# A change to a kernel

A Trainium2 kernel in raw Bass. Each change is traced through the code before it is run; then its result is given, and at the end why.

## The inputs

From the reference program:

~~~python
D_MODEL = 1024
BATCH = 1
SEQ = 256
DEPTH = 2
HEAD_DIM = 64
N_HEADS_A = 8
N_HEADS_B = 8
D_ATTN = (N_HEADS_A + N_HEADS_B) * HEAD_DIM
D_ATTN_IN = 3 * D_ATTN + N_HEADS_B
MOBA_BLOCK = 256
MOBA_TOPK = 3
MOBA_QCHUNK = 32
FOX_QBLOCK = 128
REL_BUCKETS = 32
REL_MAX_DIST = 128
SGU_CHUNK = 128
SGU_GROUPS = 8
SGU_WIDTH = D_MODEL
D_FF = 2816
PLE_DIM = 256
N_EVEN = (DEPTH + 1) // 2
N_ODD = DEPTH // 2
DN_ALPHA = (2.0 * DEPTH) ** 0.25
DN_BETA = (8.0 * DEPTH) ** -0.25
LN_EPS = 1e-5
NEG_INF = -1e30
kernel_name = "hybrid_moba_fox_gmlp_macaron_deepnorm"
_drawn_inputs = setup_inputs
def setup_inputs(seed: int = 0) -> dict:
    key = jax.random.key(seed)
    ks = jax.random.split(key, 20)
    D = D_MODEL
    def nrm(k, shape, s):
        return jax.random.normal(k, shape, jnp.float32) * s
    return {
        "x": nrm(ks[0], (BATCH, SEQ, D), 1.0),
        "p": nrm(ks[1], (DEPTH, BATCH, SEQ, PLE_DIM), 1.0),
        "ln_g": 1.0 + nrm(ks[2], (DEPTH, 3, D), 0.02),
        "ln_b": nrm(ks[3], (DEPTH, 3, D), 0.02),
        "ffn_w_gate": nrm(ks[4], (DEPTH, 2, D, D_FF), D ** -0.5),
        "ffn_w_up": nrm(ks[5], (DEPTH, 2, D, D_FF), D ** -0.5),
        "ffn_w_down": nrm(ks[6], (DEPTH, 2, D_FF, D), DN_BETA * D_FF ** -0.5),
        "attn_w_in": nrm(ks[7], (N_EVEN, D, D_ATTN_IN), D ** -0.5),
        "attn_b_f": jax.random.uniform(ks[8], (N_EVEN, N_HEADS_B), jnp.float32, 2.0, 6.0),
        "attn_w_out": nrm(ks[9], (N_EVEN, D_ATTN, D), DN_BETA * D_ATTN ** -0.5),
        "rel_bias": nrm(ks[10], (REL_BUCKETS, N_HEADS_A), 0.5),
        "sgu_w_in": nrm(ks[11], (N_ODD, D, 2 * SGU_WIDTH), D ** -0.5),
        "sgu_b_in": nrm(ks[12], (N_ODD, 2 * SGU_WIDTH), 0.02),
        "sgu_ln_g": 1.0 + nrm(ks[13], (N_ODD, SGU_WIDTH), 0.02),
        "sgu_ln_b": nrm(ks[14], (N_ODD, SGU_WIDTH), 0.02),
        "sgu_w_s": nrm(ks[15], (N_ODD, SGU_GROUPS, SGU_CHUNK, SGU_CHUNK), SGU_CHUNK ** -0.5),
        "sgu_b_s": 1.0 + nrm(ks[16], (N_ODD, SGU_GROUPS, SGU_CHUNK), 0.1),
        "sgu_w_out": nrm(ks[17], (N_ODD, SGU_WIDTH, D), DN_BETA * SGU_WIDTH ** -0.5),
        "ple_w_proj": nrm(ks[18], (DEPTH, PLE_DIM, D), PLE_DIM ** -0.5),
        "ple_w_gate": nrm(ks[19], (DEPTH, D, D), D ** -0.5),
    }
def setup_inputs(seed=0):
    import zlib
    import numpy as np
    out = dict(_drawn_inputs(seed))
    spreads = {}
    factors = {'rel_bias': 3.184, 'sgu_b_in': 8.0, 'sgu_ln_g': 8.0, 'sgu_ln_b': 8.0, 'sgu_b_s': 2.843}
    for name, (base, spread) in spreads.items():
        noise = np.random.default_rng([zlib.crc32(name.encode()), seed]).standard_normal(out[name].shape)
        drawn = base * np.exp(spread * noise) if base else spread * noise
        out[name] = __import__('jax').numpy.asarray(drawn.astype(out[name].dtype))
    for name, factor in factors.items():
        out[name] = (out[name] * factor).astype(out[name].dtype)
    return out
~~~

## The kernel

This version passes the check below. Parts that the changes do not touch are left out, as marked.

~~~python
import math
from contextlib import ExitStack
import numpy as np
import concourse.bass as bass
from concourse import mybir
F32 = mybir.dt.float32
F32R = mybir.dt.float32r
ALU = mybir.AluOpType
ACT = mybir.ActivationFunctionType
AXX = mybir.AxisListType.X
P = 128
D = 1024
S = 256
HALVES = S // P
KB = D // P
FF = 2816
FC = 256
NCH = FF // FC
HD = 64
HEADS = 8
PLE = 256
DEPTH = 2
LO_ROW = 32
C_ROWS = HD + LO_ROW + HEADS
ALPHA = (2.0 * DEPTH) ** 0.25
EPS = 1e-5
WARM = 7
NEG = -1e30
SCALE = HD ** -0.5
BUCKETS = 32
PHASES = [("ffn", 0, 0), ("attn", 0, 1), ("ffn", 0, 2), ("ple", 0, 0),
          ("ffn", 1, 0), ("sgu", 1, 1), ("ffn", 1, 2), ("ple", 1, 0)]
SGU_ORDER = [2, 3, 0, 1]
PAIR = [(0, 0), (1, 0), (0, 1), (1, 1)]
ATTN_ORDER = [
# ... lines 36 to 46 left out
PROJ_AT = HEADS + 3
# ... lines 48 to 62 left out
        for key, bank in banks:
# ... lines 64 to 66 left out
P_PHASE = 6
def p_use(k, c, h):
    return 1 if k == P_PHASE and c >= 2 - h else 0
# ... lines 70 to 85 left out
def build(nc, bucket_onehot, x_in, p_in, ln_g, ln_b, w_gate, w_up, w_down, attn_w_in, attn_b_f, attn_w_out,
          rel_bias, sgu_w_in, sgu_b_in, sgu_ln_g, sgu_ln_b, sgu_w_s, sgu_b_s, sgu_w_out, ple_w_proj,
          ple_w_gate, out):
    bases, total = phase_bases()
# ... lines 90 to 93 left out
    def g_used(m):
        return 2 * m + 3 if isinstance(m, int) and m in pair_firsts else 2 * m + 2
    bias_rows = nc.dram_tensor("bias_rows", (HEADS, 512), F32, kind="Internal").ap()
    with ExitStack() as ctx:
        def sb(name, shape, dt=F32, where=ctx):
            return where.enter_context(nc.sbuf_tensor(name, shape, dt))
        def sem(name):
            return ctx.enter_context(nc.semaphore(name))
# ... lines 102 to 104 left out
        g_hi = sb("g_hi", [P, 2, KB, 512], F32R)
        g_lo = sb("g_lo", [P, 2, KB, 512], F32R)
        x_tok = sb("x_tok", [P, HALVES, D])
        t_tok = sb("t_tok", [P, HALVES, D])
        xT_hi = sb("xT_hi", [P, KB, S], F32R)
        xT_lo = sb("xT_lo", [P, KB, S], F32R)
        stage = sb("stage", [P, HALVES, 512])
# ... lines 112 to 147 left out
        proj0 = bias_tab[:, :].rearrange("p (h j n) -> p h j n", h=2, j=2)
# ... lines 149 to 165 left out
        acc = [ctx.enter_context(nc.psum_tensor(f"acc{h}", [P, 2, 512], F32)) for h in range(2)]
        gu = [ctx.enter_context(nc.psum_tensor(f"gu{h}", [P, 512], F32)) for h in range(2)]
        tp = [ctx.enter_context(nc.psum_tensor(f"tp{h}", [P, 512], F32)) for h in range(2)]
# ... lines 169 to 174 left out
        g_done = sem("g_done")
# ... lines 176 to 178 left out
        tp_full = [sem("tp_full0"), sem("tp_full1")]
        tp_hi = [sem("tp_hi0"), sem("tp_hi1")]
        tp_taken = [sem("tp_taken0"), sem("tp_taken1")]
        act_done = sem("act_done")
        tok_ready = sem("tok_ready")
        acc_read = sem("acc_read")
        x_loaded, p_loaded = [sem("x_loaded0"), sem("x_loaded1")], sem("p_loaded")
        ln_loaded = sem("ln_loaded")
        var_ready, rstd_ready = sem("var_ready"), sem("rstd_ready")
        step = sem("step")
        const_ready, pool_step = sem("const_ready"), sem("pool_step")
        bias_in, bias_mm, bias_sb, bias_st, bias_ld = (
            sem("bias_in"), sem("bias_mm"), sem("bias_sb"), sem("bias_st"), sem("bias_ld"))
        f_loaded, f_hi, f_split, f_mm, f_exp, f_arg, f_ln, f_cum = (
            sem("f_loaded"), sem("f_hi"), sem("f_split"), sem("f_mm"), sem("f_exp"),
            sem("f_arg"), sem("f_ln"), sem("f_cum"))
        s_full, s_taken, p_ready, pv_done = sem("s_full"), sem("s_taken"), sem("p_ready"), sem("pv_done")
        o_turned, o_hi, o_split = sem("o_turned"), sem("o_hi"), sem("o_split")
        proj_full, proj_taken = sem("proj_full"), sem("proj_taken")
        out_high_front, out_front_done, ple_front_done = (
            sem("out_high_front"), sem("out_front_done"), sem("ple_front_done"))
        ws_loaded, vn_ready, mix_done, sgu_bias_ld, ws_raw = (
            sem("ws_loaded"), sem("vn_ready"), sem("mix_done"), sem("sgu_bias_ld"),
            sem("ws_raw"))
        ws_turned, ws_taken = sem("ws_turned"), sem("ws_taken")
        rows_loaded = sem("rows_loaded")
        out_done = sem("out_done")
        block = ctx.enter_context(nc.Block())
        def g_source(k, c, part):
            kind, i, s = PHASES[k]
            rows = slice(4 * part, 4 * part + 4)
            if kind == "ffn":
                cols = bass.DynSlice(c * FC, FC)
                gate = w_gate[i, s // 2].rearrange("(b p) n -> p b n", p=P)[:, rows, cols]
                up = w_up[i, s // 2].rearrange("(b p) n -> p b n", p=P)[:, rows, cols]
                return [(slice(0, 4), slice(0, FC), gate), (slice(0, 4), slice(FC, 2 * FC), up)]
            if kind == "attn":
                if c == 6:
                    v = ple_w_proj[0].rearrange("(b p) (j n) -> p b j n", p=P, n=512)[:, part]
                    return [(slice(j, j + 1), slice(0, 512), v[:, j:j + 1]) for j in range(2)]
                w, c = (attn_w_in[0], c) if c < 6 else (attn_w_out[0], c - 7)
            elif kind == "sgu":
                w, c = (sgu_w_in[0], SGU_ORDER[c]) if c < 4 else (sgu_w_out[0], c - 4)
            else:
                w = ple_w_gate[i]
            v = w.rearrange("(b p) n -> p b n", p=P)[:, rows, 512 * c:512 * c + 512]
            return [(slice(0, 2), slice(0, 512), v[:, 0:2]), (slice(2, 4), slice(0, 512), v[:, 2:4])]
        @block.sync
        def _(sp):
            def load_half(n, k, c, part):
                raw, loaded, split = ((rawA, raw_a, split_a), (rawB, raw_b, split_b))[part]
                if isinstance(n, int) and n == 1:
                    sp.wait_ge(split_q, 2 * part + 2)
                else:
                    sp.wait_ge(split, n - 1)
                for b, cols, src in g_source(k, c, part):
                    sp.dma_start(raw[:, b, cols], src).then_inc(loaded, 16)
            def load_d(m, src):
                if not (isinstance(m, int) and m == 0):
                    sp.wait_ge(split_d, m)
                sp.dma_start(rawD[:, :, :], src).then_inc(raw_d, 16)
            def load_x(h):
                sp.dma_start(x_tok[:, h, :], x_in[0, h * P:(h + 1) * P, :]).then_inc(x_loaded[h], 16)
            load_x(0)
            for quarter in range(4):
                part, ks = quarter // 2, slice(2 * (quarter % 2), 2 * (quarter % 2) + 2)
                if quarter == 3:
                    load_x(1)
                for b, cols, src in g_source(0, 0, part):
                    sp.dma_start((rawA, rawB)[part][:, ks, cols], src[:, ks]).then_inc(raw_q[quarter], 16)
            for k, (kind, i, s) in enumerate(PHASES):
                g0, d0 = bases[k]["g"], bases[k]["d"]
                chunks = {"ffn": NCH, "attn": 9, "sgu": 6, "ple": 2}[kind]
                def load_next(c, part):
                    if c + 1 < chunks:
                        load_half(g0 + c + 1, k, c + 1, part)
                    elif k + 1 < len(PHASES):
                        load_half(g0 + c + 1, k + 1, 0, part)
                if kind == "ffn":
                    down = w_down[i, s // 2].rearrange("(c b p) n -> p c b n", b=2, p=P)
                    load_next(0, 0)
                    if k == 0:
                        load_next(0, 1)
                        load_d(d0, down[:, 0])
                    else:
                        load_d(d0, down[:, 0])
                        load_next(0, 1)
                    with sp.Fori(1, NCH - 1) as c:
                        load_half(g0 + 1 + c, k, c + 1, 0)
                        load_d(d0 + c, down[:, bass.DynSlice(c, 1)])
                        load_half(g0 + 1 + c, k, c + 1, 1)
                    load_next(NCH - 1, 0)
                    load_d(d0 + NCH - 1, down[:, NCH - 1])
                    load_next(NCH - 1, 1)
                    if k == P_PHASE:
                        load_d(d0 + NCH, ple_w_proj[i].rearrange("(b p) n -> p b n", p=P))
                else:
                    for c in range(chunks):
                        for part in range(2):
                            load_next(c, part)
            for n, (j, h) in enumerate(PAIR):
                sp.wait_ge(tok_ready, bases[-1]["x"] + n + 1)
                sp.dma_start(out[0, h * P:(h + 1) * P, 512 * j:512 * j + 512],
                             x_tok[:, h, 512 * j:512 * j + 512]).then_inc(out_done, 16)
            sp.wait_ge(out_done, 4 * 16)
        @block.tensor
        def _(pe):
            def product(dst, hi, lo, w_hi, w_lo, first=True, last=True):
                for b in range(len(hi)):
                    pe.matmul(dst, hi[b], w_hi[b], start=first and b == 0, stop=False)
                    pe.matmul(dst, hi[b], w_lo[b], start=False, stop=False)
                    done = pe.matmul(dst, lo[b], w_hi[b], start=False, stop=last and b == len(hi) - 1)
                return done
            def g_piece(slot, h, dst, k_from, k_to):
                tok = slice(h * P, (h + 1) * P)
                ks = range(k_from, k_to)
                return product(dst, [xT_hi[:, b, tok] for b in ks], [xT_lo[:, b, tok] for b in ks],
                               [g_hi[:, slot, b, :] for b in ks], [g_lo[:, slot, b, :] for b in ks],
                               first=k_from == 0, last=k_to == KB)
            def g_product(n, slot, h, dst, operand_wait=None, between=None, parts=(0, 1), front=None):
                for part in parts:
                    if operand_wait is not None:
                        operand_wait(part, h)
                    if h == 0:
                        pe.wait_ge((split_a, split_b)[part], n)
                    done = g_piece(slot, h, dst, 4 * part, 4 * part + 4)
                    if part == 0 and front is not None:
                        done.then_inc(front, 1)
                    if part == 0 and between is not None:
                        between()
                done.then_inc(g_done, 1)
            def g_first(dst, turn_1):
                for quarter in range(4):
                    pe.wait_ge(split_q, quarter + 1)
                    if quarter == 3:
                        turn_1()
                    done = g_piece(0, 0, dst, 2 * quarter, 2 * quarter + 2)
                done.then_inc(g_done, 1)
            def bank_free(bank, uses):
                if not (isinstance(uses, int) and uses == 0):
                    pe.wait_ge(gu_taken[bank], uses)
            def d_product(m, slot, h, hi, lo, first, last, js=(0, 1)):
                pe.wait_ge(split_d, m + 1)
                for j in js:
                    cols = slice(512 * j, 512 * j + 512)
                    done = product(acc[h][:, j, :], [hi[:, b, :] for b in range(2)],
                                   [lo[:, b, :] for b in range(2)],
                                   [d_hi[:, slot, b, cols] for b in range(2)],
                                   [d_lo[:, slot, b, cols] for b in range(2)], first=first, last=last)
                    if j == 0 and last:
                        done.then_inc(d_first, 1)
                if 1 in js:
                    done.then_inc(d_done, 1)
            def transposes(bank, use, srcs):
                if not (isinstance(use, int) and use == 0):
                    pe.wait_ge(tp_taken[bank], use)
                for q, src in enumerate(srcs):
                    rows = src.shape[0]
                    done = pe.transpose(tp[bank][0:src.shape[1], rows * q:rows * q + rows], src,
                                        ident[0:rows, 0:rows])
                done.then_inc(tp_full[bank], 1)
            def token_transposes(src, h, use, needs):
                for j in range(2):
                    pe.wait_ge(*needs[j])
                    transposes(j, use, [src[:, h, 512 * j + P * q:512 * j + P * q + P] for q in range(4)])
            def xT_block_wait(use):
                return lambda j, h: pe.wait_ge(tp_taken[j], use[h] + 1)
            def ln_turn_block(h, j, x0, use):
                pe.wait_ge(tok_ready, x0 + 2 * h + j + 1)
                transposes(j, use[h], [x_tok[:, h, 512 * j + P * q:512 * j + P * q + P] for q in range(4)])
            def ln_turn(h, x0, use):
                for j in range(2):
                    ln_turn_block(h, j, x0, use)
            def g_product_turning(n, slot, h, dst, operand_wait, turn_block):
                for part, ks in ((0, 4), (1, KB - 1)):
                    operand_wait(part, h)
                    if h == 0:
                        pe.wait_ge((split_a, split_b)[part], n)
                    g_piece(slot, h, dst, 4 * part, ks)
                turn_block(0)
                g_piece(slot, h, dst, KB - 1, KB).then_inc(g_done, 1)
                turn_block(1)
            pe.wait_ge(const_ready, 1)
# ... lines 362 to 365 left out
            def half1():
                token_transposes(x_tok, 1, 1, [(x_loaded[1], 16)] * 2)
            half1_block = None
            for k, (kind, i, s) in enumerate(PHASES):
                B = bases[k]
                g0, d0, u0, t0, x0, a0 = (B[q] for q in ("g", "d", "u", "t", "x", "a"))
                x_wait = xT_block_wait(use)
                if kind == "ffn":
                    def up(c, cs, h, between=None, operand_wait=None):
                        bank_free(h, u0 + c)
                        g_product(g0 + c, (g0 + cs) % 2, h, gu[h][:, :], operand_wait, between)
                    def turn(c, cs, h):
                        pe.wait_ge(gu_taken[h], u0 + c + 1)
                        transposes(h, t0 + c + p_use(k, cs, h), [stage[:, h, FC + P * b:FC + P * b + P] for b in range(2)])
                    def down(c, cs, h, js=(0, 1)):
                        pe.wait_ge(tp_taken[h], t0 + c + (2 if k == P_PHASE and cs >= 1 else 1))
                        if k == 0 and cs == 0 and h == 1:
                            pe.wait_ge(bias_sb, 1)
                        at = 2 if h == 1 and cs == NCH - 1 else h
                        d_product(d0 + c, (d0 + cs) % 2, h, hT_hi[:, at], hT_lo[:, at], first=cs == 0,
                                  last=cs == NCH - 1, js=js)
                    def chunk(c, cs):
                        up(c, cs, 0)
                        turn(c - 1, cs - 1, 1)
                        down(c - 1, cs - 1, 0)
                        up(c, cs, 1)
                        turn(c, cs, 0)
                        down(c - 1, cs - 1, 1)
# ... lines 394 to 399 left out
                    else:
                        bank_free(0, u0)
                        g_product_turning(g0, g0 % 2, 0, gu[0][:, :], x_wait, half1_block)
                    up(0, 0, 1, operand_wait=x_wait)
                    if k == 0:
# ... lines 405 to 422 left out
                    g_piece((g0 + c) % 2, 1, gu[1][:, :], 0, 2)
                    down(c, c, 0)
                    g_piece((g0 + c) % 2, 1, gu[1][:, :], 2, KB).then_inc(g_done, 1)
                    down(c - 1, c - 1, 1, (0,))
                    turn(c, c, 1)
                    down(c - 1, c - 1, 1, (1,))
                    use = (t0 + NCH + p_use(k, c, 0), t0 + NCH + p_use(k, c, 1) + 1)
                    ln_turn(0, x0, use)
                    down(c, c, 1)
                    def half1(x0=x0, use=use):
                        ln_turn(1, x0, use)
                    def half1_block(j, x0=x0, use=use):
                        ln_turn_block(1, j, x0, use)
                if kind == "ple":
                    for n, (j, h) in enumerate(PAIR):
                        if n < 2:
                            bank_free(j, u0)
                        else:
                            pe.wait_ge(act_done, a0 + n - 1)
                        if n == 3 and k + 1 < len(PHASES):
                            ln_turn(0, x0, (t0, t0 + 1))
                        if n == 1 and i == 0:
                            for part, ks in ((0, 4), (1, 6)):
                                pe.wait_ge((split_a, split_b)[part], g0 + j)
                                g_piece((g0 + j) % 2, h, gu[j][:, :], 4 * part, ks)
                            half1()
                            g_piece((g0 + j) % 2, h, gu[j][:, :], 6, KB).then_inc(g_done, 1)
                        elif n == 2 and i == 0:
                            for part in range(2):
                                x_wait(part, h)
                                done = g_piece((g0 + j) % 2, h, gu[j][:, :], 4 * part, 4 * part + 4)
                                done.then_inc((ple_front_done, g_done)[part], 1)
                        else:
                            g_product(g0 + j, (g0 + j) % 2, h, gu[j][:, :], x_wait if n % 2 == 0 else None)
                        if n == 1 and i == 1:
                            half1()
                            d_product(d0, d0 % 2, 0, pT_hi[:, 0], pT_lo[:, 0], first=True, last=True)
                        if n == 2 and i == 1:
                            d_product(d0, d0 % 2, 1, pT_hi[:, 1], pT_lo[:, 1], first=True, last=True)
                    use = (t0, t0 + 1)
                    def half1(x0=x0, use=use):
                        ln_turn(1, x0, use)
                if kind == "attn":
                    def scores(n):
                        g, hh, sl = n // HEADS, n % HEADS, n % 2
                        rows, blk = slice(HD * (hh % 2), HD * (hh % 2) + HD), 4 * g + hh // 2
                        if n == 0:
                            pe.wait_ge(f_arg, 1)
                        if hh == 0:
                            for b in range(2):
                                pe.wait_ge(tp_taken[b], t0 + tp_of[("turn", 3 * g + 1, b)][1] + 1)
                        if n >= 2:
                            pe.wait_ge(s_taken, n - 1)
                        if n == HEADS:
                            pe.wait_ge(const_ready, 3)
# ... lines 478 to 486 left out
                    def probs_turn(n):
                        pe.wait_ge(p_ready, n + 1)
                        bank, at = tp_of[("probs", n)]
                        transposes(bank, t0 + at, [probs[:, bank, P * q:P * q + P] for q in range(3)])
# ... lines 491 to 504 left out
                    def proj(q):
# ... lines 506 to 509 left out
                        if q < 2:
                            pe.wait_ge(tok_ready, x0 + j + 1)
                        else:
                            pe.wait_ge(proj_taken, q - 1)
                        slot = (g0 + 6) % 2
                        done = product(acc[1][:, j, :], [pT_hi[:, h, b, :] for b in range(2)],
                                       [pT_lo[:, h, b, :] for b in range(2)],
                                       [g_hi[:, slot, 4 * b + j, :] for b in range(2)],
                                       [g_lo[:, slot, 4 * b + j, :] for b in range(2)])
                        done.then_inc((proj_full, g_done)[j], 1)
                    for e in ATTN_ORDER:
                        if e[0] == "g":
                            c, h = e[1:]
                            bank_free(h, u0 + c)
                            if c == 0 and h == 0:
                                g_product_turning(g0, g0 % 2, 0, gu[0][:, :], x_wait, half1_block)
                            else:
                                g_product(g0 + c, (g0 + c) % 2, h, gu[h][:, :], x_wait if c == 0 else None)
                        elif e[0] == "g front":
                            c, h = e[1:]
# ... lines 530 to 533 left out
                        elif e[0] == "g back":
                            c, h = e[1:]
                            if h == 0:
                                pe.wait_ge(split_b, g0 + c)
                            g_piece((g0 + c) % 2, h, gu[h][:, :], 4, KB).then_inc(g_done, 1)
                        elif e[0] == "pT":
                            h = e[1]
# ... lines 541 to 546 left out
                        elif e[0] == "forget":
                            pe.wait_ge(f_split, 1)
                            product(acc[0][0:HEADS, 0, 0:S], [wf_hi[:, b, :] for b in range(KB)],
                                    [wf_lo[:, b, :] for b in range(KB)], [xT_hi[:, b, :] for b in range(KB)],
                                    [xT_lo[:, b, :] for b in range(KB)]).then_inc(f_mm, 1)
                        elif e[0] == "cT":
                            pe.wait_ge(f_cum, 1)
# ... lines 554 to 580 left out
                        elif e[0] == "oT":
                            h = e[1]
                            pe.wait_ge(tok_ready, x0 + 2 + h + 1)
                            transposes(tp_of[e][0], t0 + tp_of[e][1],
                                       [t_tok[:, h, 512 + P * q:512 + P * q + P] for q in range(4)])
                    out0, y_turn = g0 + 7, None
                    after = (t0 + 6 + HEADS + 1, t0 + 6 + HEADS + 2)
                    def y_wait(j, h):
                        bank, at = tp_of[("oT", h)]
                        pe.wait_ge(tp_taken[bank], t0 + at + 1)
                if kind == "sgu":
                    def mix(h):
                        pe.wait_ge(vn_ready, 2 * (h + 1))
                        for g in range(HEADS):
                            done = pe.matmul(acc[h][:, g // 4, P * (g % 4):P * (g % 4) + P], ws_T[:, g, :],
                                             v_sgu[:, h, P * g:P * g + P], start=True, stop=True)
                        done.then_inc(mix_done, 1)
                    def y_turn(h):
                        token_transposes(t_tok, h, t0 + h, [(tok_ready, x0 + 2 * h + j + 1) for j in range(2)])
                    for n, (c, h) in enumerate((c, h) for c in range(4) for h in range(2)):
                        bank_free(n % 2, u0 + n // 2)
                        if n == 0:
                            g_product_turning(g0 + c, (g0 + c) % 2, h, gu[0][:, :], x_wait, half1_block)
                        else:
                            g_product(g0 + c, (g0 + c) % 2, h, gu[n % 2][:, :], x_wait if c == 0 else None)
                        if n == 0:
                            pe.wait_ge(ws_loaded, 1)
# ... lines 608 to 618 left out
                    def y_wait(j, h, use=use):
                        pe.wait_ge(tp_taken[j], use[h] + 1)
                if kind in ("attn", "sgu"):
                    for n, (j, h) in enumerate(PAIR):
                        def x_turn(x0=x0 + 4, after=after):
                            ln_turn(0, x0, after)
# ... lines 625 to 636 left out
                    def half1_block(j, x0=x0 + 4, use=use):
                        ln_turn_block(1, j, x0, use)
        @block.scalar
        def _(act):
            def copy(dst, src, scale=1.0):
                return act.activation(dst, src, ACT.Copy, scale=scale)
            def hi_g(n, part):
                raw, loaded, done = ((rawA, raw_a, high_a), (rawB, raw_b, high_b))[part]
                hi_g_into(n, n % 2, part)
            def hi_g_into(n, slot, part):
                raw, loaded, done = ((rawA, raw_a, high_a), (rawB, raw_b, high_b))[part]
                act.wait_ge(loaded, 32 * n)
                if not (isinstance(n, int) and n < 2):
                    act.wait_ge(g_done, g_used(n - 2))
                copy(g_hi[:, slot, 4 * part:4 * part + 4, :], raw[:, :, :]).then_inc(done, 1)
            def hi_d(m, slot, free=None):
                act.wait_ge(raw_d, 16 * m + 16)
                if not (isinstance(m, int) and m < 2):
                    act.wait_ge(d_done, 2 * m - 2 if free is None else free)
                copy(d_hi[:, slot, :, :], rawD[:, :, :]).then_inc(high_d, 1)
            def xT_high(h, use):
                for j in range(2):
                    xT_high_block(j, h, use + h, bank=j)
            def xT_high_block(j, h, use, bank):
                act.wait_ge(tp_full[bank], use + 1)
                copy(xT_hi[:, 4 * j:4 * j + 4, h * P:(h + 1) * P],
                     tp[bank][:, :].rearrange("p (b t) -> p b t", b=4)).then_inc(tp_hi[bank], 1)
            def hT_high(h, use, at=None):
                act.wait_ge(tp_full[h], use + 1)
                copy(hT_hi[:, h if at is None else at, :, :], tp[h][:, 0:2 * P].rearrange("p (b t) -> p b t", b=2)).then_inc(tp_hi[h], 1)
            xT_high(0, 0)
            for quarter in range(4):
                raw, ks = (rawA, rawB)[quarter // 2], slice(2 * (quarter % 2), 2 * (quarter % 2) + 2)
                act.wait_ge(raw_q[quarter], 32)
                copy(g_hi[:, 0, 2 * quarter:2 * quarter + 2, :], raw[:, ks, :]).then_inc(high_q, 1)
            def half1():
                xT_high(1, 0)
            for k, (kind, i, s) in enumerate(PHASES):
                B = bases[k]
                g0, d0, u0, t0, x0, a0 = (B[q] for q in ("g", "d", "u", "t", "x", "a"))
                last_phase = k + 1 == len(PHASES)
                if kind == "ffn":
                    def gate(c, h, value=None):
                        act.wait_ge(g_done, 2 * c + (2 * g0 + h + 1))
                        act.activation(stage[:, h, 0:FC], gu[h][:, 0:FC], ACT.Silu).then_inc(act_done, 1)
                    def chunk(c, cs):
                        slot = (g0 + cs + 1) % 2
# ... lines 684 to 712 left out
                    hi_g(g0 + NCH, 0)
                    hi_d(d0 + c, (d0 + c) % 2)
                    gate(c, 0)
                    hT_high(1, t0 + c - 1 + p_use(k, c - 1, 1))
                    hi_g(g0 + NCH, 1)
                    hT_high(0, t0 + c + p_use(k, c, 0))
                    gate(c, 1)
                    hT_high(1, t0 + c + p_use(k, c, 1), at=2)
                    use = t0 + NCH + p_use(k, c, 0)
                    xT_high(0, use)
                    if k == 0:
                        act.wait_ge(f_loaded, 16)
                        copy(wf_hi[:, :, :], wf_raw[:, :, :]).then_inc(f_hi, 1)
                    def half1(use=use):
                        xT_high(1, use)
                if kind == "ple":
                    for part in range(2):
                        hi_g(g0 + 1, part)
                    if i == 1:
                        hi_d(d0, d0 % 2, free=2 * (d0 - 2) + 3)
                    for n, (j, h) in enumerate(PAIR):
                        if n == 2 - (i == 0):
                            half1()
                        if n == 2 and i == 0:
                            act.wait_ge(raw_a, 32 * (g0 + 2))
                            act.wait_ge(ple_front_done, 1)
                            copy(g_hi[:, g0 % 2, 0:4, :], rawA[:, :, :]).then_inc(high_a, 1)
                        act.wait_ge(g_done, 2 * g0 + n + 1)
                        if n >= 2:
                            act.wait_ge(tok_ready, x0 + n - 1)
                        act.activation(stage[:, j, :], gu[j][:, :], ACT.Sigmoid).then_inc(act_done, 1)
                        if n == 2 and not last_phase:
                            xT_high(0, t0)
                            hi_g(g0 + 2, 1)
                    def half1(use=t0):
                        xT_high(1, use)
                if kind == "attn":
                    def hi_rows(n, part, rows):
                        raw = (rawA, rawB)[part]
                        act.wait_ge((raw_a, raw_b)[part], 32 * n)
                        act.wait_ge(g_done, g_used(n - 2))
                        return copy(g_hi[:, n % 2, 4 * part + rows.start:4 * part + rows.stop, :], raw[:, rows, :])
                    for e in ATTN_ORDER:
                        if e[0] in ("g", "g back"):
                            c, h = e[1:]
                            if c == 5:
                                hi_rows(g0 + 6, h, slice(0, 2)).then_inc((high_a, high_b)[h], 1)
                            else:
                                hi_g(g0 + c + 1, h)
                            if c == 0 and h == 0:
                                half1()
                            act.wait_ge(g_done, 2 * (g0 + c) + h + 1)
                            if c % 3 == 2:
                                g = c // 3
                                copy(v_att[:, h, 512 * g:512 * g + 512], gu[h][:, :]).then_inc(gu_taken[h], 1)
                            else:
                                if c > 0:
                                    before = {1: 0, 3: 1, 4: 3}[c]
# ... lines 771 to 784 left out
                        elif e[0] == "head":
# ... lines 786 to 794 left out
                            if 1 <= n <= 2 * HEADS:
                                b, at = tp_of[("probs", n - 1)]
                                act.wait_ge(tp_full[b], t0 + at + 1)
                                if n >= 3:
                                    act.wait_ge(pv_done, n - 2)
                                copy(probsT[:, b, :], tp[b][:, 0:384]).then_inc(tp_taken[b], 1)
                            if PROJ_AT < n <= PROJ_AT + 4:
                                q = n - PROJ_AT - 1
                                if q % 2 == 0:
                                    act.wait_ge(proj_full, q // 2 + 1)
                                else:
                                    act.wait_ge(g_done, 2 * (g0 + 6) + q // 2 + 1)
                                copy(proj0[:, q // 2, q % 2, :], acc[1][:, q % 2, :]).then_inc(proj_taken, 1)
                            if PROJ_AT <= n < PROJ_AT + 4:
                                part, rows = (n - PROJ_AT) // 2, (n - PROJ_AT) % 2
                                done = hi_rows(g0 + 7, part, slice(2 * rows, 2 * rows + 2))
                                done.then_inc((out_high_front, (high_a, high_b)[part])[rows], 1)
                            if n in (15, 16):
                                h = n - 15
                                act.wait_ge(o_turned, h + 1)
                                copy(xT_hi[:, 0:4, h * P:(h + 1) * P],
                                     acc[1][:, h, :].rearrange("p (b t) -> p b t", b=4)[:, :, ::-1]).then_inc(o_hi, 1)
                        elif e[0] == "oT":
                            h = e[1]
# ... lines 819 to 823 left out
                    def hi_after():
                        act.wait_ge(raw_a, 32 * (g0 + 9))
                        act.wait_ge(out_front_done, 1)
                        copy(g_hi[:, (g0 + 9) % 2, 0:4, :], rawA[:, :, :]).then_inc(high_a, 1)
                        hi_g(g0 + 9, 1)
                        xT_high(0, end)
                if kind == "sgu":
                    def gelu(n, dst, cols):
                        act.wait_ge(gu_taken[n % 2], u0 + n // 2 + 1)
                        act.activation(dst[:, cols[0], 512 * cols[1]:512 * cols[1] + 512], stage[:, n % 2, :],
                                       ACT.Gelu_apprx_tanh).then_inc(act_done, 1)
                    hi_g(g0 + 1, 0)
                    half1()
# ... lines 837 to 860 left out
                    def hi_after():
                        act.wait_ge(raw_a, 32 * (g0 + 6))
                        act.wait_ge(out_front_done, 2)
                        copy(g_hi[:, (g0 + 6) % 2, 0:4, :], rawA[:, :, :]).then_inc(high_a, 1)
                        xT_high(0, end)
                        hi_g(g0 + 6, 1)
                if kind in ("attn", "sgu"):
                    hi_after()
                    def half1(use=end):
                        xT_high(1, use)
        @block.vector
        def _(dve):
            steps = [0]
            def link(instruction):
                instruction.then_inc(step, 1)
                steps[0] += 1
                dve.wait_ge(step, steps[0])
            def low(dst, src, hi):
                return dve.tensor_tensor(dst, src, hi.bitcast(F32), ALU.subtract)
            def lo_g_into(n, slot, part):
                raw, high, done = ((rawA, high_a, split_a), (rawB, high_b, split_b))[part]
                ks = slice(4 * part, 4 * part + 4)
                dve.wait_ge(high, n)
                low(g_lo[:, slot, ks, :], raw[:, :, :], g_hi[:, slot, ks, :]).then_inc(done, 1)
            def lo_g(n, part):
                lo_g_into(n, n % 2, part)
            def lo_d(m, slot):
                dve.wait_ge(high_d, m + 1)
                low(d_lo[:, slot, :, :], rawD[:, :, :], d_hi[:, slot, :, :]).then_inc(split_d, 1)
            def xT_low(h, use):
                for j in range(2):
                    xT_low_block(j, h, use + h, bank=j)
            def xT_low_block(j, h, use, bank):
                dve.wait_ge(tp_hi[bank], use + 1)
                part = (slice(None), slice(4 * j, 4 * j + 4), slice(h * P, (h + 1) * P))
                low(xT_lo[part], tp[bank][:, :].rearrange("p (b t) -> p b t", b=4), xT_hi[part])\
                    .then_inc(tp_taken[bank], 1)
            def hT_low(h, use, at=None):
                at = h if at is None else at
                dve.wait_ge(tp_hi[h], use + 1)
                low(hT_lo[:, at, :, :], tp[h][:, 0:2 * P].rearrange("p (b t) -> p b t", b=2), hT_hi[:, at, :, :])\
                    .then_inc(tp_taken[h], 1)
            def ln_moments(h, done):
                link(done)
                link(dve.bn_aggr(mean_var[:, h, :], stats[:, h, :]))
                dve.tensor_scalar(var_eps[:, h:h + 1], mean_var[:, h, 1:2], EPS, None, ALU.add)\
                    .then_inc(var_ready, 1)
            def ln_stats(src, h):
                for j in range(2):
                    done = dve.bn_stats(stats[:, h, 6 * j:6 * j + 6], src[:, 512 * j:512 * j + 512])
                ln_moments(h, done)
            def ln_apply_row(src, dst, h, ln, ready):
                if h == 0:
                    dve.wait_ge(ln_loaded, 32 * (ln + 1))
                blocks = [slice(512 * j, 512 * j + 512) for j in range(2)]
                for cols in blocks:
                    dve.scalar_tensor_tensor(out=src[:, cols], in0=src[:, cols], scalar=mean_var[:, h, 0:1],
                                             in1=gamma[:, cols], op0=ALU.subtract, op1=ALU.mult).then_inc(step, 1)
                steps[0] += 2
                dve.wait_ge(rstd_ready, 2 * ln + h + 1)
                for j, cols in enumerate(blocks):
                    dve.wait_ge(step, steps[0] - 1 + j)
                    dve.scalar_tensor_tensor(out=dst[:, cols], in0=src[:, cols], scalar=rstd[:, h:h + 1],
                                             in1=beta[:, cols], op0=ALU.mult, op1=ALU.add).then_inc(ready, 1)
            def ln_apply(src, dst, h, ln, j, ready):
                if j == 0 and h == 0:
                    dve.wait_ge(ln_loaded, 32 * (ln + 1))
                cols = slice(512 * j, 512 * j + 512)
                link(dve.scalar_tensor_tensor(out=src[:, cols], in0=src[:, cols], scalar=mean_var[:, h, 0:1],
                                              in1=gamma[:, cols], op0=ALU.subtract, op1=ALU.mult))
                if j == 0:
                    dve.wait_ge(rstd_ready, 2 * ln + h + 1)
                dve.scalar_tensor_tensor(out=dst[:, cols], in0=src[:, cols], scalar=rstd[:, h:h + 1],
                                         in1=beta[:, cols], op0=ALU.mult, op1=ALU.add).then_inc(ready, 1)
            def residual(h, j, r0, done):
                dve.wait_ge(*done)
                cols = slice(512 * j, 512 * j + 512)
                dve.scalar_tensor_tensor(out=t_tok[:, h, cols], in0=x_tok[:, h, cols], scalar=ALPHA,
                                         in1=acc[h][:, j, :], op0=ALU.mult, op1=ALU.add).then_inc(acc_read, 1)
                dve.wait_ge(acc_read, r0 + 2 * h + j + 1)
                return dve.bn_stats(stats[:, h, 6 * j:6 * j + 6], t_tok[:, h, cols])
            def x_apply(h, ln, j):
                ln_apply(t_tok[:, h, :], x_tok[:, h, :], h, ln, j, tok_ready)
            def norm_half1(r0, ln, done, use):
                def apply():
                    ln_apply_row(t_tok[:, 1, :], x_tok[:, 1, :], 1, ln, tok_ready)
                return lambda: ln_moments(1, residual(1, 1, r0, done)), apply, lambda: xT_low(1, use)
# ... lines 948 to 955 left out
            def half1():
                for part in half1_steps:
                    part()
            for k, (kind, i, s) in enumerate(PHASES):
                B = bases[k]
# ... lines 961 to 963 left out
                if kind == "ffn":
                    def gated(c, h):
                        dve.wait_ge(act_done, 2 * c + (a0 + h + 1))
                        dve.scalar_tensor_tensor(out=stage[:, h, FC:2 * FC], in0=stage[:, h, 0:FC], scalar=0.5,
                                                 in1=gu[h][:, FC:2 * FC], op0=ALU.mult, op1=ALU.mult)\
                            .then_inc(gu_taken[h], 1)
# ... lines 970 to 1013 left out
                    x_apply(0, ln0, 0)
                    gated(c, 1)
                    x_apply(0, ln0, 1)
                    hT_low(1, v0 + c + p_use(k, c, 1), at=2)
                    use = v0 + NCH + p_use(k, c, 0)
                    xT_low(0, use)
                    residual(1, 0, r0, (d_first, 2 * f0 + 2))
                    if k == 0:
                        dve.wait_ge(f_hi, 1)
                        low(wf_lo[:, :, :], wf_raw[:, :, :], wf_hi[:, :, :]).then_inc(f_split, 1)
                    light = False
                    half1_steps = norm_half1(r0, ln0, (d_done, 2 * (d0 + NCH)), use)
                if kind == "ple":
                    stats_1, apply_1, low_1 = half1_steps
                    stats_1()
                    lo_g(g0 + 1, 0)
                    lo_g(g0 + 1, 1)
                    apply_1()
                    if i == 1:
                        lo_d(d0, d0 % 2)
                        low_1()
                    for n, (j, h) in enumerate(PAIR):
                        cols = slice(512 * j, 512 * j + 512)
                        if n == 2 and not last_phase:
                            lo_g(g0 + 2, 0)
                        if n % 2 == 0 and i == 1:
                            dve.wait_ge(d_done, 2 * d0 + h + 1)
                        dve.wait_ge(act_done, a0 + n + 1)
                        p_part = proj0[:, h, j, :] if i == 0 else acc[h][:, j, :]
                        dve.tensor_tensor(stage[:, j, :], stage[:, j, :], p_part, ALU.mult)\
                            .then_inc(gu_taken[j], 1)
                        dve.wait_ge(gu_taken[j], u0 + n // 2 + 1)
                        dve.tensor_tensor(x_tok[:, h, cols], x_tok[:, h, cols], stage[:, j, :], ALU.add)\
                            .then_inc(tok_ready, 1)
                        if n == 0 and i == 0:
                            low_1()
                        if n == 2 and not last_phase:
                            xT_low(0, v0)
                            lo_g(g0 + 2, 1)
                    light = True
                    half1_steps = (lambda use=v0: xT_low(1, use),)
                if kind == "attn":
                    def group_out(g, halves=(0, 1)):
                        cols = slice(HEADS * g, HEADS * g + HEADS)
                        if 0 in halves:
                            dve.wait_ge(pv_done, HEADS * (g + 1))
                            link(dve.reciprocal(row_inv[:, :, cols], row_sum[:, :, cols]))
                        for q in halves:
                            dve.tensor_tensor(
                                t_tok[:, q, 512 * g:512 * g + 512].rearrange("p (n d) -> p n d", d=HD),
                                heads_out[g][q].rearrange("p (n d) -> p n d", d=HD),
                                row_inv[:, q, cols].unsqueeze(2).to_broadcast([P, HEADS, HD]),
                                ALU.mult).then_inc(tok_ready, 1)
                    half1()
                    for e in ATTN_ORDER:
                        if e[0] in ("g", "g back"):
                            c, h = e[1:]
                            if c == 5:
                                dve.wait_ge((high_a, high_b)[h], g0 + 6)
                                rows = slice(4 * h, 4 * h + 2)
                                low(g_lo[:, (g0 + 6) % 2, rows, :], (rawA, rawB)[h][:, 0:2, :],
                                    g_hi[:, (g0 + 6) % 2, rows, :]).then_inc((split_a, split_b)[h], 1)
                            else:
                                lo_g(g0 + c + 1, h)
# ... lines 1078 to 1097 left out
                        elif e[0] == "exp":
                            dve.wait_ge(f_exp, 1)
                            link(dve.tensor_scalar(lf[:, 4, :], lf[:, 3, :], 1.0, None, ALU.add))
                            dve.tensor_scalar(lf[:, 7, :], lf[:, 4, :], -1.0, None, ALU.add).then_inc(f_arg, 1)
                            link(dve.reciprocal(lf[:, 0, :], lf[:, 4, :]))
                            dve.wait_ge(f_arg, 2)
# ... lines 1104 to 1124 left out
                        elif e[0] == "cT":
                            for h in range(HALVES):
                                dve.wait_ge(tp_full[h], t0 + tp_of[("cT", h)][1] + 1)
                                dve.tensor_copy(c_tok[:, h, :], tp[h][:, 0:HEADS]).then_inc(tp_taken[h], 1)
                        elif e[0] == "head":
                            n = e[1]
# ... lines 1131 to 1185 left out
                if kind == "sgu":
                    def biased(n, c):
                        at = 512 * SGU_ORDER[c]
                        dve.wait_ge(g_done, 2 * g0 + n + 1)
                        if n >= 2:
                            dve.wait_ge(act_done, a0 + n - 1)
                        dve.tensor_tensor(stage[:, n % 2, :], gu[n % 2][:, :], bias_tab[:, at:at + 512], ALU.add)\
                            .then_inc(gu_taken[n % 2], 1)
                    def gate_y(h):
                        dve.wait_ge(mix_done, h + 1)
                        dve.wait_ge(act_done, a0 + 7 + h)
                        for g in range(HEADS):
                            cols = slice(P * g, P * g + P)
                            done = dve.scalar_tensor_tensor(
                                out=t_tok[:, h, cols], in0=acc[h][:, g // 4, P * (g % 4):P * (g % 4) + P],
                                scalar=bs_col[:, g:g + 1], in1=u_sgu[:, h, cols], op0=ALU.add, op1=ALU.mult)
                            if g % 4 == 3:
                                done.then_inc(tok_ready, 1)
                    half1()
                    dve.wait_ge(sgu_bias_ld, 16)
# ... lines 1206 to 1211 left out
                    lo_g(g0 + 2, 1)
                    dve.wait_ge(act_done, a0 + 3)
                    ln_stats(v_sgu[:, 0, :], 0)
                    biased(3, 1)
# ... lines 1216 to 1260 left out
            def load_ln(ln):
                g, b = [(ln_g[i, s], ln_b[i, s]) for i, s in ((0, 0), (0, 1), (0, 2), (1, 0))][ln] if ln < 4 \
                    else ((sgu_ln_g[0], sgu_ln_b[0]), (ln_g[1, 1], ln_b[1, 1]), (ln_g[1, 2], ln_b[1, 2]))[ln - 4]
                for dst, src in ((gamma, g), (beta, b)):
                    pool.dma_start(dst[:, :], src.partition_broadcast(P)).then_inc(ln_loaded, 16)
# ... lines 1266 to 1323 left out
def bucket_of(n):
    exact = BUCKETS // 2
    if n < exact:
        return n
    big = exact + int(np.float32(np.log(np.float32(n / exact))) / np.float32(math.log(128 / exact))
                      * np.float32(BUCKETS - exact))
    return min(big, BUCKETS - 1)
_INS = ["x", "p", "ln_g", "ln_b", "ffn_w_gate", "ffn_w_up", "ffn_w_down", "attn_w_in", "attn_b_f", "attn_w_out",
        "rel_bias", "sgu_w_in", "sgu_b_in", "sgu_ln_g", "sgu_ln_b", "sgu_w_s", "sgu_b_s", "sgu_w_out",
        "ple_w_proj", "ple_w_gate"]
def kernel(**inputs):
# ... lines 1335 to 1341 left out
    args = [nc.dram_tensor("in_bucket_onehot", onehot.shape, F32, kind="ExternalInput").ap()]
    for name in _INS:
        a = np.ascontiguousarray(inputs[name])
        arrays[f"in_{name}"] = a
        args.append(nc.dram_tensor(f"in_{name}", a.shape, mybir.dt.from_np(a.dtype), kind="ExternalInput").ap())
    out = nc.dram_tensor("out_0", (1, S, D), F32, kind="ExternalOutput").ap()
# ... lines 1348 to 1351 left out
~~~

## The check

Each version is built for the chip and then run in the instruction-level simulator with its race detector on. The run must end, and the outputs must be finite and agree with the reference within bounds. A version can fail by a data race, a semaphore race, a deadlock, NaN or inf, wrong values, a read of memory that it has not written, or a refusal by the build. The simulator fills memory that was never written with NaN and refuses most reads of bytes that still belong to an earlier tile.

## Change 1, to the kernel above

~~~diff
--- before.py
+++ after.py
@@ -203,6 +203,8 @@
         ws_turned, ws_taken = sem("ws_turned"), sem("ws_taken")
         rows_loaded = sem("rows_loaded")
         out_done = sem("out_done")
+        last_front = sem("last_front")
+        LAST = [slice(0, 256), slice(256, 512)]
         block = ctx.enter_context(nc.Block())
         def g_source(k, c, part):
             kind, i, s = PHASES[k]
@@ -277,10 +279,11 @@
                         for part in range(2):
                             load_next(c, part)
             for n, (j, h) in enumerate(PAIR):
-                sp.wait_ge(tok_ready, bases[-1]["x"] + n + 1)
-                sp.dma_start(out[0, h * P:(h + 1) * P, 512 * j:512 * j + 512],
-                             x_tok[:, h, 512 * j:512 * j + 512]).then_inc(out_done, 16)
-            sp.wait_ge(out_done, 4 * 16)
+                for piece, cols in enumerate(LAST if n == 3 else [slice(0, 512)]):
+                    sp.wait_ge(tok_ready, bases[-1]["x"] + n + piece + 1)
+                    sp.dma_start(out[0, h * P:(h + 1) * P, 512 * j + cols.start:512 * j + cols.stop],
+                                 x_tok[:, h, 512 * j + cols.start:512 * j + cols.stop]).then_inc(out_done, 16)
+            sp.wait_ge(out_done, 5 * 16)
         @block.tensor
         def _(pe):
             def product(dst, hi, lo, w_hi, w_lo, first=True, last=True):
@@ -447,6 +450,14 @@
                                 g_piece((g0 + j) % 2, h, gu[j][:, :], 4 * part, ks)
                             half1()
                             g_piece((g0 + j) % 2, h, gu[j][:, :], 6, KB).then_inc(g_done, 1)
+                        elif n == 3 and k + 1 == len(PHASES):
+                            tok, slot = slice(h * P, (h + 1) * P), (g0 + j) % 2
+                            for cols, signal in zip(LAST, (last_front, g_done)):
+                                done = product(gu[j][:, cols], [xT_hi[:, b, tok] for b in range(KB)],
+                                               [xT_lo[:, b, tok] for b in range(KB)],
+                                               [g_hi[:, slot, b, cols] for b in range(KB)],
+                                               [g_lo[:, slot, b, cols] for b in range(KB)])
+                                done.then_inc(signal, 1)
                         elif n == 2 and i == 0:
                             for part in range(2):
                                 x_wait(part, h)
@@ -737,9 +748,15 @@
                             act.wait_ge(raw_a, 32 * (g0 + 2))
                             act.wait_ge(ple_front_done, 1)
                             copy(g_hi[:, g0 % 2, 0:4, :], rawA[:, :, :]).then_inc(high_a, 1)
-                        act.wait_ge(g_done, 2 * g0 + n + 1)
                         if n >= 2:
                             act.wait_ge(tok_ready, x0 + n - 1)
+                        if n == 3 and last_phase:
+                            act.wait_ge(last_front, 1)
+                            act.activation(stage[:, j, LAST[0]], gu[j][:, LAST[0]], ACT.Sigmoid).then_inc(act_done, 1)
+                            act.wait_ge(g_done, 2 * g0 + n + 1)
+                            act.activation(stage[:, j, LAST[1]], gu[j][:, LAST[1]], ACT.Sigmoid).then_inc(act_done, 1)
+                            continue
+                        act.wait_ge(g_done, 2 * g0 + n + 1)
                         act.activation(stage[:, j, :], gu[j][:, :], ACT.Sigmoid).then_inc(act_done, 1)
                         if n == 2 and not last_phase:
                             xT_high(0, t0)
@@ -1038,8 +1055,16 @@
                             lo_g(g0 + 2, 0)
                         if n % 2 == 0 and i == 1:
                             dve.wait_ge(d_done, 2 * d0 + h + 1)
+                        p_part = proj0[:, h, j, :] if i == 0 else acc[h][:, j, :]
+                        if n == 3 and last_phase:
+                            for piece, part in enumerate(LAST):
+                                dve.wait_ge(act_done, a0 + n + piece + 1)
+                                link(dve.tensor_tensor(stage[:, j, part], stage[:, j, part], p_part[:, part], ALU.mult))
+                                cols = slice(512 * j + part.start, 512 * j + part.stop)
+                                dve.tensor_tensor(x_tok[:, h, cols], x_tok[:, h, cols], stage[:, j, part], ALU.add)\
+                                    .then_inc(tok_ready, 1)
+                            continue
                         dve.wait_ge(act_done, a0 + n + 1)
-                        p_part = proj0[:, h, j, :] if i == 0 else acc[h][:, j, :]
                         dve.tensor_tensor(stage[:, j, :], stage[:, j, :], p_part, ALU.mult)\
                             .then_inc(gu_taken[j], 1)
                         dve.wait_ge(gu_taken[j], u0 + n // 2 + 1)
~~~

### Trace

1. The hunks in order.
   - Setup: a new semaphore `last_front`, and `LAST = [slice(0, 256), slice(256, 512)]`.
   - Sync queue: the output of n = 3 is stored as two pieces. The waits are on `tok_ready` and the final wait is `out_done` 5*16.
   - Tensor queue: in the last phase, n = 3 becomes two products into column halves of `gu[j]`, signalling `last_front` and then `g_done`.
   - Scalar queue: the `g_done` wait moves below the `tok_ready` wait. For n = 3 there are two sigmoids into halves of `stage[:, j]`, with two `act_done` increments.
   - Vector queue: `p_part` moves up. For n = 3 there are two multiply and add pairs, with `link` between them, two `tok_ready` increments and no `gu_taken`.

2. Store counts. `PAIR` gives n = 0..3 as (0,0), (1,0), (0,1), (1,1). With X = `bases[-1]["x"]`, n = 0, 1, 2 wait for X+1, X+2, X+3. For n = 3, piece 0 waits for X+3+0+1 = X+4 and piece 1 for X+5. The vector queue makes one increment for each of n = 0, 1, 2 and two for n = 3, so X+5 is reached. There are 3 + 2 = 5 stores of 16 each, and `sp.wait_ge(out_done, 5 * 16)` is the full sum, so no partial completion count can meet it. The destinations are columns 512:768 and 768:1024 of rows 128:256, which are disjoint and in bounds.

3. `act_done` counts. The sigmoids of n = 0, 1, 2 bring a0+1, a0+2, a0+3. The two of n = 3 bring a0+4 and a0+5. The vector queue waits at `a0 + n + piece + 1`, which is a0+4 and then a0+5. The tensor queue at n = 3 waits for `act_done` of a0 + 3 - 1 = a0+2, the sigmoid of n = 1. That sigmoid was the last reader of `gu[1]`, so overwriting the bank from its start is ordered.

4. Is the moved `g_done` wait a deadlock? For n = 2 the scalar queue now waits for `tok_ready` x0+1 first, and for n = 3 x0+2. These come from the vector adds of n = 0 and n = 1, which need only sigmoids already issued plus `d_done` for h = 0. The tensor queue issues that `d_product` at n = 1 without needing a later sigmoid. Both waits were there before, and only their order changed. No cycle arises.

5. Operands of the new products. j = 1, h = 1, `tok` = 128:256, `slot` = (g0+1) % 2. The old branch would call `g_product` with no operand wait and h = 1, so it would make no split wait either. The waits for `split_a` and `split_b` at g0+1 were made at n = 1, where h is 0. The half-1 blocks of `xT` were awaited at n = 2 by `x_wait` for both parts. The operands are therefore written before they are read. Each output is [128, 256] fp32, 1 KiB in a 2 KiB bank, which is legal. Each list has 8 blocks, so each product is 24 matmuls.

6. Does the second group's start flag destroy the first half? The second product begins with `start=first and b == 0`, which is true. PSUM (Partial Sum Buffer) in the Trainium skill states that such a matmul clears the written bits of the whole 2 KiB bank over the written quadrants, while the data stays. The first group is already finished, since the two groups run one after the other. Columns 0:256 receive no later accumulation, so their values survive.

7. The vector pieces. `link` increments `step` and waits for it, so the product in `stage[:, 1, part]` has landed before the add reads it. `p_part` is `acc[1][:, 1, :]`, because i = 1 in this phase. `d_done` for h = 1 was awaited at n = 2 by 2*d0+2. Both slices are 256 wide. `gu_taken[1]` loses its final increment, but this is the last phase. No printed wait after it needs that value, since the second branch waits on nothing but `act_done` and `step`.

8. `stage[:, 1]` reuse. The sigmoid of piece 0 waits for `tok_ready` x0+2, the add of n = 1 that last read `stage[:, 1]`. Piece 1 writes columns 256:512 while the vector engine works on 0:256. Those are disjoint bytes of SBUF, where no bank rule applies.

9. What orders the first sigmoid against the second product in PSUM? The tensor queue runs:
   - the product into `gu[1][:, 0:256]`, `done.then_inc(last_front, 1)`;
   - at once the product into `gu[1][:, 256:512]`, with no wait in the loop body.

   The scalar queue runs `act.wait_ge(last_front, 1)`, then `act.activation(stage[:, j, LAST[0]], gu[j][:, LAST[0]], ...)`. `gu[1]` is declared as `[P, 512]` F32, which is exactly 2 KiB per partition, so both halves lie in one bank on all four quadrants. When `last_front` fires, 24 matmuls of 256 columns remain, and `g_done` comes only after the last. The sigmoid reads the bank while TensorE writes it. The columns differ, but the Trainium skill's page on PSUM says that a TensorE write and a ScalarE read in one bank and quadrant collide even at disjoint columns, and that guarding must go by bank.

10. Does any other wait close the gap? The scalar queue's preceding waits are `tok_ready` x0+2 and the earlier `g_done` for n = 2, both satisfied by events before or independent of the second product. The tensor queue's next wait after `last_front` does not exist. Nothing puts the read before the second product or after it.

11. Contrast with the printed bank discipline. `d_first` lets `residual` read `acc[h][:, 0, :]` while TensorE fills `acc[h][:, 1, :]`, but `acc` is `[P, 2, 512]`, so those are two separate banks. `hT_low` waits on `tp_hi` so that the two readers of a `tp` bank follow each other. The early signal of the change splits one bank instead, which these do not.

12. The second sigmoid waits for `g_done` 2*g0+4, after all tensor writes to `gu[1]`. The vector engine reads `acc[1]`, not `gu[1]`, in this phase, so it adds no further conflict.

13. Weighing. Counts, operands, values and the store path all close. The one open place is the read of `gu[1][:, 0:256]` unordered with the matmuls into `gu[1][:, 256:512]` of the same bank. It is present on every schedule, because no semaphore separates them. No earlier fault was found. The remaining doubt is whether the detector treats disjoint columns of one bank as a conflict. The forecast is a PSUM bank conflict reported between the first half sigmoid and the second product.

Verdict before the run: it fails with a data race (chance of passing: 14 in 100).

### Result

The version failed with a data race.

~~~text
PsumBankConflict: PSUM bank conflict (core 0): Activation READ(gu1) and the earlier PE WRITE(gu1) both use PSUM bank 5, partitions 0-31, and nothing orders them: the earlier instruction is PE instruction #4669 and engine Activation is only synchronized with PE instructions through #4650.
Prior Instruction I-3879 :  PE Matmult out=[dt.float32@gu1_set+256:[[512, 128], [1, 256]]] in=[dt.float32r@g_hi_set+3328:[[8192, 128], [1, 256]], dt.float32r@xT_hi_set+1664:[[2048, 128], [1, 128]]] start_tensor_calc=False stop_tensor_calc=False tile_size=(128, 128) tile_position=(0, 0) 
Current Instruction I-4878 : ACT Activation wait:S[last_front]>=1 out=[dt.float32@stage_set+512:[[1024, 128], [1, 256]]] in=[dt.float32@gu1_set:[[512, 128], [1, 256]], 0, 1, 0] func=ActivationFunctionType.Sigmoid  update:S[act_done]++1
~~~

## Trying a fix

Step 9 found it. The prior write at `gu1_set+256`, PE #4669, is the 19th matmul of the second product (b = 6); Activation is ordered only through #4650, which carries `last_front`. The repair must give that product another bank: `tp[1]`, free since `x_wait` at n = 2.

~~~diff
--- before.py
+++ after.py
@@ -453,6 +453,6 @@
                         elif n == 3 and k + 1 == len(PHASES):
                             tok, slot = slice(h * P, (h + 1) * P), (g0 + j) % 2
-                            for cols, signal in zip(LAST, (last_front, g_done)):
-                                done = product(gu[j][:, cols], [xT_hi[:, b, tok] for b in range(KB)],
+                            for bank, cols, signal in zip((gu[j], tp[j]), LAST, (last_front, g_done)):
+                                done = product(bank[:, cols], [xT_hi[:, b, tok] for b in range(KB)],
                                                [xT_lo[:, b, tok] for b in range(KB)],
                                                [g_hi[:, slot, b, cols] for b in range(KB)],
@@ -755,5 +755,5 @@
                             act.activation(stage[:, j, LAST[0]], gu[j][:, LAST[0]], ACT.Sigmoid).then_inc(act_done, 1)
                             act.wait_ge(g_done, 2 * g0 + n + 1)
-                            act.activation(stage[:, j, LAST[1]], gu[j][:, LAST[1]], ACT.Sigmoid).then_inc(act_done, 1)
+                            act.activation(stage[:, j, LAST[1]], tp[j][:, LAST[1]], ACT.Sigmoid).then_inc(act_done, 1)
                             continue
                         act.wait_ge(g_done, 2 * g0 + n + 1)
~~~

No matmul writes `gu[1]` after `last_front`, so the first sigmoid reads a quiet bank; the second reads `tp[1]` after `g_done`. The new risk is an earlier reader of `tp[1]`: `tp_taken[1]` at n = 2 follows both `xT_high` and `xT_low`, and no printed transpose comes later in the last phase. All counts and PSUM space stay. Left-out lines hold a small remaining doubt. Chance of passing: 92 in 100.

The patched version passed the check.

The run confirms that `gu[1]` followed by `tp[1]` passes the check; the patched version was not run on a chip. The patch cures the fault: no matmul writes the bank of the first sigmoid after `last_front`. It adds no wait and gives up none of the change's split product, sigmoids and stores. `tp[0]` would have served too, since `x_wait` at n = 2 covers both banks. Another bank is not the only repair, as the "must" of the try says: a wait of the tensor queue for the first sigmoid's `act_done` at a0+4, before the second product, would order the pair as well, but the two would then no longer overlap.

## Why change 1 failed

The deciding rule is on the Trainium skill's page on PSUM, and the message applies it: accesses by different engines to one bank and quadrant need an order, even at disjoint columns. Before the change, one `g_done` after the whole n = 3 product gave that order, since the only sigmoid waited for it.

A chip is harmed too where the accesses overlap: the page reports error 1004 and mostly wrong data in the colliding read (not run here).

The trace in hindsight. The forecast was right. Step 9 decided it, and step 10 confirmed that no other wait orders the pair. The result settles the doubt left in step 13: the detector does count disjoint columns of one bank as a conflict. Step 6 rightly separated the start flag, which leaves the first half's data intact, from the bank conflict. The "need only" of step 4 is too narrow: in the last phase `low_1()` stands before the adds in the vector queue and waits for the scalar queue's `half1()` at n = 2. That call comes before the moved waits, so the conclusion of step 4 holds. The message stops at the conflict, but the patched version keeps the store counts, `act_done` counts, operand waits and linked vector pieces of steps 2 to 8, and it passed.

To carry over. When one PSUM product is split into column pieces so that a reader can start early, check that the matmuls still to come write another bank or quadrant than the one being read, or that a wait orders them with the read. Disjoint columns within one bank and quadrant need an order between the engines.
